# A change to a kernel

A Trainium2 kernel in Tile. Each change is traced through the code before it is run; then its result is given, and at the end why.

## The inputs

From the reference program:

~~~python
D_MODEL = 1024
BATCH = 1
SEQ = 1024
DEPTH = 1
HEAD_DIM = 64
N_FOX_HEADS = 8
N_SB_HEADS = 8
FOX_WIDTH = N_FOX_HEADS * HEAD_DIM
SB_WIDTH = N_SB_HEADS * HEAD_DIM
MIX_WIDTH = FOX_WIDTH + SB_WIDTH
IN_COLS = 3 * FOX_WIDTH + 3 * SB_WIDTH + N_FOX_HEADS
Q_BLOCK = 128
N_MEM = 256
N_MEM_HEADS = 4
MEM_HEAD_DIM = D_MODEL // N_MEM_HEADS
D_FF = ((8 * D_MODEL // 3 + 255) // 256) * 256
CONV_WIDTH = 3
EPS = 1e-6
kernel_name = "hybrid_fox_stickbreak_memxattn_convffn"
_drawn_inputs = setup_inputs
def setup_inputs(seed: int = 0) -> dict:
    key = jax.random.key(seed)
    ks = jax.random.split(key, 24)
    f32 = jnp.float32
    def nrm(k, shape, fan_in):
        return jax.random.normal(k, shape, f32) * (fan_in ** -0.5)
    def gain(k, shape):
        return 1.0 + 0.02 * jax.random.normal(k, shape, f32)
    return {
        "x": jax.random.normal(ks[0], (BATCH, SEQ, D_MODEL), f32),
        "mem": jax.random.normal(ks[1], (BATCH, N_MEM, D_MODEL), f32),
        "attn_norm_g": gain(ks[2], (DEPTH, D_MODEL)),
        "w_in": nrm(ks[3], (DEPTH, D_MODEL, IN_COLS), D_MODEL),
        "b_forget": jnp.linspace(1.0, 6.0, N_FOX_HEADS, dtype=f32)[None, :]
                    + 0.1 * jax.random.normal(ks[4], (DEPTH, N_FOX_HEADS), f32),
        "fox_out_g": gain(ks[5], (DEPTH, FOX_WIDTH)),
        "sb_out_g": gain(ks[6], (DEPTH, SB_WIDTH)),
        "w_out": nrm(ks[7], (DEPTH, MIX_WIDTH, D_MODEL), MIX_WIDTH),
        "xattn_norm_g": gain(ks[8], (DEPTH, D_MODEL)),
        "mem_norm_g": gain(ks[9], (DEPTH, D_MODEL)),
        "w_mq": nrm(ks[10], (DEPTH, D_MODEL, D_MODEL), D_MODEL),
        "w_mkv": nrm(ks[11], (DEPTH, D_MODEL, 2 * D_MODEL), D_MODEL),
        "w_mo": nrm(ks[12], (DEPTH, D_MODEL, D_MODEL), D_MODEL),
        "ffn_norm_g": gain(ks[13], (DEPTH, D_MODEL)),
        "w_up": nrm(ks[14], (DEPTH, D_MODEL, 2 * D_FF), D_MODEL),
        "conv_w": nrm(ks[15], (DEPTH, CONV_WIDTH, 2 * D_FF), CONV_WIDTH),
        "conv_b": 0.02 * jax.random.normal(ks[16], (DEPTH, 2 * D_FF), f32),
        "w_down": nrm(ks[17], (DEPTH, D_FF, D_MODEL), D_FF),
        "final_norm_g": gain(ks[18], (D_MODEL,)),
    }
def setup_inputs(seed=0):
    import zlib
    import numpy as np
    out = dict(_drawn_inputs(seed))
    spreads = {}
    factors = {'attn_norm_g': 2.669,
     'fox_out_g': 5.226,
     'sb_out_g': 5.088,
     'xattn_norm_g': 8.0,
     'mem_norm_g': 8.0,
     'ffn_norm_g': 4.772,
     'conv_b': 4.984,
     'final_norm_g': 2.903}
    for name, (base, spread) in spreads.items():
        noise = np.random.default_rng([zlib.crc32(name.encode()), seed]).standard_normal(out[name].shape)
        drawn = base * np.exp(spread * noise) if base else spread * noise
        out[name] = __import__('jax').numpy.asarray(drawn.astype(out[name].dtype))
    for name, factor in factors.items():
        out[name] = (out[name] * factor).astype(out[name].dtype)
    return out
~~~

## The kernel

This version passes the check below. Parts that the changes do not touch are left out, as marked.

~~~python
from bisect import insort
from contextlib import ExitStack
from heapq import heappop, heappush
import concourse.bass as bass
import concourse.tile as tile
from concourse import mybir
from concourse._compat import with_exitstack
from concourse.masks import make_identity
F32 = mybir.dt.float32
F32R = mybir.dt.float32r
BF16 = mybir.dt.bfloat16
AF = mybir.ActivationFunctionType
# ... lines 13 to 16 left out
P = 128
D = 1024
KC = D // P
S = 1024
TB = S // P
# ... lines 22 to 38 left out
        self.eng, self.length, self.f, self.after = eng, length, f, after
        self.take, self.give, self.at, self.late, self.lock, self.behind, self.seq = take, give, at, late, lock, behind, seq
        self.begin = self.end = None
class Plan:
    def __init__(self, bufs, ahead=None):
        self.bufs, self.steps, self.emitted, self.ahead = dict(bufs), [], 0, ahead
    def add(self, eng, length, f, after=(), take=(), give=(), at=0.0, late=200, lock=False,
            behind=None):
        s = Step(eng, length, f, list(after), list(take), list(give), at, late, lock, behind,
                 len(self.steps))
        self.steps.append(s)
        return s
# ... lines 51 to 60 left out
    def run(self):
# ... lines 62 to 73 left out
        while len(order) < len(left):
# ... lines 75 to 77 left out
            for eng, q in due.items():
                if free[eng] > now:
                    continue
                for n, (_, _, ready, s) in enumerate(q):
# ... lines 82 to 89 left out
                    slow = s.lock and other and locked[other] > now
# ... lines 91 to 93 left out
                    if s.lock:
# ... lines 95 to 98 left out
                    heappush(events, s.end + s.late)
                    for f in followers.get(s.seq, ()):
                        missing[f.seq] -= 1
                        if not missing[f.seq]:
                            insort(due[f.eng], (f.at, f.seq, max(p.end + p.late * (self.ahead is None or p.eng != f.eng) for p in f.after), f))
# ... lines 104 to 114 left out
def hybrid_block(ctx, tc, x, mem, w, wf, pcol, bfg, fing, out):
    nc = tc.nc
    V, A, G, T = nc.vector, nc.scalar, nc.gpsimd, nc.tensor
# ... lines 118 to 147 left out
    def make_w(rp, wp):
        def get(i, eng=G, later=None):
            hi = wp.tile([P, 1024], F32R, tag="whi", name=f"whi{i}")
            lo = wp.tile([P, 1024], F32R, tag="wlo", name=f"wlo{i}")
            for c in (slice(0, 512), slice(512, 1024)):
                raw = rp.tile([P, 512], F32, tag="wraw", name=f"wraw{i}", bufs=3)
                in_turn("load", lambda: nc.sync.dma_start(raw, w[i, :, c]))
                if eng is A:
                    A.activation(hi[:, c], raw, AF.Copy)
                else:
                    in_turn("high", lambda: G.tensor_scalar(out=hi[:, c], in0=raw, scalar1=1.0, scalar2=0.0,
                                                            op0=ALU.mult, op1=ALU.add))
                def low(c=c, raw=raw):
                    in_turn("low", lambda: V.tensor_tensor(lo[:, c], raw, hi[:, c].bitcast(F32), op=ALU.subtract))
                if later is None:
                    low()
                else:
                    later.append(low)
            return hi, lo
# ... lines 167 to 171 left out
    def split(hi, lo, ps, scale):
        if isinstance(scale, float):
            A.activation(hi, ps, AF.Copy, scale=scale)
        else:
            A.activation(hi, ps, AF.Identity, scale=scale)
        V.scalar_tensor_tensor(out=lo, in0=ps, scalar=scale, in1=hi.bitcast(F32),
                               op0=ALU.mult, op1=ALU.subtract)
    def norm_half(src_tiles, gcol, hi, lo, pst, wk, n=4, tags=(("T", 2),), xtag="xn", eng=V, then=()):
# ... lines 180 to 192 left out
        if then:
            last_w["low"] = i_
        for f in then:
            f()
        for kc in range(KC):
# ... lines 198 to 201 left out
            split(hi[kc], lo[kc], pt[:, :n * P], col(gcol + kc))
    ti = 0
    wp = ctx.enter_context(tc.tile_pool(name="wp", bufs=2, reuse_waits="tile"))
    getw = make_w(wp, wp)
    slot_pool = {}
    ta = ctx.enter_context(tc.tile_pool(name="ta", bufs=1, reuse_waits="tile"))
    pad = ctx.enter_context(tc.tile_pool(name="pad", bufs=1, side="right"))
    V.memset(pad.tile([P, 56], F32, name="pad"), 0.0)
    tb_ = ctx.enter_context(tc.tile_pool(name="tb", bufs=1, side="right", reuse_waits="tile"))
    sqp = ctx.enter_context(tc.tile_pool(name="sqp", bufs=1, reuse_waits="tile"))
    slot_pool.update({0: ta, 3: ta, 1: tb_, 2: tb_})
    def slot(k, nm, kc=KC, dt=F32R):
        t = slot_pool[k].tile([P, 4096], dt, tag=f"t{k}", name=nm)
        return t.rearrange("p (k c) -> p k c", k=kc)
    qkp = {"f": ctx.enter_context(tc.tile_pool(name="qkf", bufs=2, reuse_waits="tile"))}
    vp = ctx.enter_context(tc.tile_pool(name="vp", bufs=3, reuse_waits="tile"))
    def slot_list(k, nm, kc=KC):
        t = slot(k, nm, kc)
        return [t[:, i, :] for i in range(kc)]
    def half(k, l, nm):
        return slot_list(k, nm + "h"), slot_list(l, nm + "l")
    def eight(nm, n):
        t = [qkp["f"].tile([P, 1024], F32R, tag=g, name=f"{nm}_{g}{i}", bufs=b)
             for g, b, i in (("q", 2, 0), ("q", 2, 1), ("k1", 2, 0), ("k1", 2, 1), ("k20", 1, 0))]
        v5 = vp.tile([P, 2, 1024], F32R, tag="v", name=nm + "_v0")
        v7 = vp.tile([P, 2, 1024], F32R, tag="v", name=nm + "_v1")
# ... lines 228 to 232 left out
    ps = att.enter_context(tc.tile_pool(name="ps", bufs=2, space=PSUM, reuse_waits="tile"))
    first_w, later = [], []
    hT = [half(0, 1, "h1_0"), half(2, 3, "h1_1")]
    with tc.tile_pool(name="nx", bufs=4, side="right", reuse_waits="tile") as nx:
        for th in range(2):
# ... lines 238 to 263 left out
    sw = att.enter_context(tc.tile_pool(name="sw", bufs=2, reuse_waits="tile"))
    def forget():
# ... lines 266 to 269 left out
        A.activation(wfh, wfr, AF.Copy)
# ... lines 271 to 274 left out
        for th in range(2):
            pf = ps.tile([P, 512], F32, tag="P", name="pf")
# ... lines 277 to 279 left out
            A.activation(fz[:, th * 512:(th + 1) * 512], pf[:8, :], AF.Identity, bias=bf)
        A.activation(fe, fz, AF.Abs)
        A.activation(fe, fe, AF.Exp, scale=-1.0)
        A.activation(fe, fe, AF.Ln, bias=1.0)
        V.tensor_scalar(out=fz, in0=fz, scalar1=-1.0, scalar2=0.0, op0=ALU.mult, op1=ALU.max)
        V.tensor_tensor_scan(out=fc, data0=fz, data1=fe, initial=0.0, op0=ALU.add, op1=ALU.add)
        nc.sync.dma_start(negc_d, fc)
# ... lines 287 to 293 stand in the diff
    def act(n):
        return 45 + n * 0.93
# ... lines 296 to 301 stand in the diff
            t["raw"] = sw.tile([P, 1024], F32, tag="aw", name=f"wraw{i}")
            nc.sync.dma_start(t["raw"], w[i])
        l_ = plan.add(DMA, 1800, load, [d_ for grp in groups[-4:] for d_ in grp.done], ["aw"], at=at, late=1800)
        out_ = []
        for n in range(2):
            tag, bufs = ("tl", NL) if key[1] + n < 2 else ("ost", 2)
            def high(n=n):
                t["hi"].append(sw.tile([P, 512], F32R, tag="pth", name=f"whi{i}", bufs=NT))
                A.activation(t["hi"][n], t["raw"][:, n * 512:(n + 1) * 512], AF.Copy)
            def low(n=n, tag=tag, bufs=bufs):
                t["lo"].append(sw.tile([P, 512], F32R, tag="ptl" if tag == "tl" else tag, name=f"wlo{i}", bufs=bufs))
                V.tensor_tensor(t["lo"][n], t["raw"][:, n * 512:(n + 1) * 512], t["hi"][n].bitcast(F32), op=ALU.subtract)
            h_ = plan.add(ACT, act(512), high, [l_] + chain[3] + out_[-2:-1], ["th"], at=at)
            out_ += [h_, plan.add(DVE, dve(512), low, [h_], [tag], at=at, lock=True)]
        return out_
# ... lines 317 to 325 stand in the diff
                    t["hi"] = wp.tile([P, 1024], F32R, tag="whi", name=f"whi{i}")
                A.activation(t["hi"][:, c], t["raw", n], AF.Copy)
            def low(n=n, c=c):
                if n == 0:
                    t["lo"] = wp.tile([P, 1024], F32R, tag="wlo", name=f"wlo{i}")
# ... lines 331 to 340 stand in the diff
        return [weights[i][a].rearrange("p (k c) -> p k c", k=k) for a in ("hi", "lo")]
    vdone, qkdone, rowdone = {}, {}, {}
    line = []
    def proj_v(pr, wi, pace, ready=None):
        pvs = {}
        def products(tb, k, kc0):
            if k == 0 and kc0 == 0:
                pvs[tb] = ps.tile([P, 512], F32, tag="P", name="pv")
# ... lines 349 to 353 left out
        def high(tb):
            if pr not in vts:
                vts[pr] = [vp.tile([P, TB, 2, 2 * HD], F32R, tag="v", name=f"v{pr}{a}") for a in range(2)]
            p4 = pvs[tb][:, :256].rearrange("p (h d) -> p h d", h=4)
            for a in range(2):
                A.activation(vts[pr][a][:, tb, :, :HD], p4[:, 2 * a:2 * a + 2, :], AF.Copy)
        def low(tb):
# ... lines 361 to 364 left out
        h_ = []
        for tbs in ((0, 1), (2,), (3,), (4,), (5,), (6, 7)):
            for k in range(2):
                for tb in tbs:
                    for kc0 in (0, 2):
                        at = pace(6 * mm(256))
                        last = k == 1 and tb == 7 and kc0 == 2
                        line.append(plan.add(PE, 6 * mm(256), lambda tb=tb, k=k, kc0=kc0: products(tb, k, kc0),
                                             line[-1:] + ready[k], ["P"] * (k == 0 and kc0 == 0),
                                             ["hi", "hi", "lo", "lo"] * last, at=at))
                    if k == 1:
                        x_ = plan.add(ACT, 2 * act(128), lambda tb=tb: high(tb), [line[-1]] + h_,
                                      ["v", "v"] * (tb == 0), at=at - E_LEAD)
                        h_ = [x_]
                        vdone[pr, tb] = plan.add(DVE, 2 * dve(128), lambda tb=tb: low(tb), [x_], [], ["P"], at=at - E_LEAD)
    def proj_qk(kind, pr, wi, pace, ready):
# ... lines 381 to 390 left out
        def high(which, th):
# ... lines 392 to 395 left out
            for a in range(2):
                if which == 0:
                    A.activation(t_["q"][a][r[a], c], pq[r[a], :], AF.Copy, scale=0.125)
                else:
                    A.activation(t_["k1"][a][r[a], c], pq[r[a], :], AF.Copy)
                    A.activation(t_["k1"][a][r[1 - a], c], pq[r[a], :], AF.Copy)
        def low(which, th):
# ... lines 403 to 410 left out
        for which in range(2):
            for th in range(2):
                for kc in range(KC):
                    at = pace(3 * mm(512))
                    line.append(plan.add(PE, 3 * mm(512), lambda which=which, th=th, kc=kc: products(which, th, kc),
                                         line[-1:] + ready[which], ["P"] * (kc == 0),
                                         ["hi", "lo"] * (th == 1 and kc == KC - 1), at=at))
                qkdone[kind, pr, which, th, "read"] = line[-1]
                rows = [rowdone[kind, pr - 1, a, g] for a in range(2) for g in range(2)] if pr else []
                h_ = plan.add(ACT, (2 + 2 * which) * act(512), lambda which=which, th=th: high(which, th), [line[-1]] + rows,
                              at=at - E_LEAD)
                qkdone[kind, pr, which, th] = [plan.add(DVE, 2 * dve(512), lambda which=which, th=th: low(which, th),
                                                        [h_], [], ["P"], at=at - E_LEAD)]
    def proj_mem(wi, pace, ready):
        cell = {}
        def room():
            mk_ = slot(1, "mk")
            mT_ = slot(0, "mT")
            mk.extend([mk_[:, :, a * NMEM:(a + 1) * NMEM] for a in range(2)])
            cell["mT"] = [[mT_[:, kc, a * NMEM:(a + 1) * NMEM] for kc in range(KC)] for a in range(2)]
            nc.sync.dma_start(mT_.rearrange("p k c -> p (k c)").bitcast(F32), mT_d.bitcast(F32))
        moved = plan.add(DMA, 100, room, [qkdone["s", 3, 1, 0, "read"]], at=0, late=8000)
        def keys(c, kc0):
            mT = cell["mT"]
            if kc0 == 0:
                cell["pk", c] = ps.tile([P, 512], F32, tag="P", name="pk")
            wt = parts(wi + c, KC)
            for kc in range(kc0, kc0 + 2):
                mm3(cell["pk", c][:, :NMEM], (wt[0][:, kc, :], wt[1][:, kc, :]), (mT[0][kc], mT[1][kc]),
                    kc == 0, kc == KC - 1)
# ... lines 441 to 455 stand in the diff
            for kc0 in range(0, KC, 2):
                at = pace(6 * mm(256))
                line.append(plan.add(PE, 6 * mm(256), lambda c=c, kc0=kc0: keys(c, kc0),
# ... lines 459 to 464 stand in the diff
                    at = pace(3 * mm(512))
                    line.append(plan.add(PE, 3 * mm(512), lambda nh=nh, kc=kc, mb=mb: vals(nh, kc, mb),
                                         line[-1:] + ready[KC + 4 * nh + kc // 2], ["P", "P"] * (kc == 0 and mb == 0),
# ... lines 468 to 474 stand in the diff
        def __init__(self, kind, pr, a, g, m):
            self.kind, self.pr, self.a, self.g, self.m = kind, pr, a, g, m
            self.rows, self.sp = {}, {}
        def scores(self):
            kind, pr, a, g = self.kind, self.pr, self.a, self.g
            self.done = []
            for j in range(4):
# ... lines 482 to 486 left out
                need = qkdone[kind, pr, 0, g] + sum([qkdone[kind, pr, 1, th] for th in range(g + 1)], [])
                ms = []
                for n, (c0, w_) in enumerate(ch):
                    ms.append(plan.add(PE, 2 * mm(w_), lambda i=i, c_=c_, n=n, c0=c0, w_=w_:
                                       self.score(i, c_, n, c0, w_), need + ms,
                                       ["S"] + [f"p{i}", "fx" if kind == "f" else "aw"] * (n == 0), at=at,
                                       behind=before[0]))
                    before[0] = ms[-1]
                self.last_score = ms[-1]
                if kind == "f":
                    prev = [plan.add(POOL, 250, lambda i=i, c_=c_: self.fox0(i, c_), [negcs[2 * pr + a]["in"]], ["nm"],
                                     at=at - R_STEP, lock=True, behind=before[1])]
                    before[1] = prev[0]
                    for n, (c0, w_) in enumerate(ch):
                        last = n == len(ch) - 1
                        prev = [plan.add(DVE, 100 + dve(w_) + 130 * last + 175 * (last and w_ > P),
                                         lambda i=i, c_=c_, n=n, c0=c0, w_=w_: self.fox1(i, c_, n, c0, w_),
                                         prev + [ms[n]], [],
                                         ["S"] + ["nm"] * last + ["negc"] * (i == 7 and last), at=at)]
# ... lines 506 to 508 left out
                    o_ = plan.add(POOL, 100 + n0 * 1.05, lambda i=i, c_=c_: self.fox3(i, c_), [r_], [], ["fx"], at=at, lock=True)
                    last = e_
                else:
# ... lines 512 to 520 left out
                    o_ = plan.add(POOL, 200 + n0 * 2.3, lambda i=i, c_=c_: self.sb4(i, c_), [s_] + pos, [], ["aw"], at=at,
                                  lock=True)
                    last = ng[-1]
                self.done.append(o_)
# ... lines 525 to 577 left out
        def values(self):
            kind, pr, a, g, m = self.kind, self.pr, self.a, self.g, self.m
            nkb = 4 * g + 4
            t_, h_, l_, o_ = chain
            for kb in range(nkb):
# ... lines 583 to 588 left out
                l_ = [plan.add(DVE, dve(n), lambda kb=kb, n=n: self.low(kb, n), h_ + l_, ["tl"], ["T"], at=at)]
                o_ = [plan.add(PE, 2 * mm(n), lambda kb=kb, n=n: self.apply(kb, n), l_ + o_ + [vdone[pr, kb]],
                               ["O"] * (kb == 0), ["th", "tl"] + ["v"] * (kb == 7 and a == 1), at=at)]
            chain[:] = t_, h_, l_, o_
            e_ = plan.add(ACT, act(512), self.end1, o_, ["ost"] * (a == 0), at=at)
# ... lines 594 to 599 left out
            if not keep:
                z_ = plan.add(DMA, 200, self.end5, [y_], at=at, late=2000)
                stored.setdefault(kind, []).append(z_)
                plan.add(DMA, 0, lambda: None, [z_], [], ["th", "tl"], at=at)
            q_ = plan.add(ACT, act(512), self.end6, [y_], [], ["ost"] * (pr == 0), at=at)
            if pr > 0:
                q_ = plan.add(POOL if pr < 3 else DVE, 1280 if pr < 3 else dve(512), self.end7, [q_], [], ["ost"], at=at,
                              lock=True)
# ... lines 608 to 616 left out
        def high(self, kb, n):
            t = self.sp["th", kb] = sw.tile([P, 512], F32R, tag="pth", name="pth", bufs=NT)
            A.activation(t[:, 512 - n:], self.sp["pt", kb][:, 512 - n:], AF.Copy)
        def low(self, kb, n):
# ... lines 621 to 630 left out
        def end1(self):
# ... lines 632 to 636 left out
            A.activation(self.o[self.a * HD:(self.a + 1) * HD, :], self.po[HD:, :], AF.Copy)
# ... lines 638 to 669 left out
    rsg = [const.tile([P, TB], F32, name=f"rsg{s}") for s in range(2)]
# ... lines 671 to 686 left out
    vts, qks, osts, mk, mv = {}, {}, {}, [], []
# ... lines 688 to 697 left out
        at = spot[0] - 1 + spot[1] / (share[spot[0]] * 1e3)
        spot[1] += length
        return at
    def mixed_first(wi, pace, ready):
        m, xs, x_, moved = {}, {}, {}, {}
        def room(th, k):
            t = slot(k, f"mxf{th}")
            m[th] = [t[:, 4 * a:4 * a + 4, :] for a in range(2)]
        def load(th, a, kc):
            nc.sync.dma_start(m[th][a][:, kc, :].bitcast(F32), mix_d[a][kc][:, th * 512:(th + 1) * 512].bitcast(F32))
        for th, k, after in ((0, 3, [qkdone["s", 3, 1, 1, "read"]]), (1, 0, line[-1:])):
            r_ = plan.add(DMA, 0, lambda th=th, k=k: room(th, k), after, at=0, late=500)
            for kc in range(4):
                moved[th, kc] = [plan.add(DMA, 900, lambda th=th, a=a, kc=kc: load(th, a, kc),
                                          [r_] + stored["f"][th::2], at=0, late=2600) for a in range(2)]
        def load_x(nh, t2):
            rows = slice(t2 * 2 * P, (t2 + 1) * 2 * P)
            xs[nh, t2] = sw.tile([P, D], F32, tag="negc", name="xs", bufs=2).rearrange("p (b c) -> p b c", b=2)
            nc.sync.dma_start(xs[nh, t2], x[rows, nh * 512:(nh + 1) * 512].rearrange("(b p) c -> p b c", p=P))
        def store_x(nh, t2):
            rows = slice(t2 * 2 * P, (t2 + 1) * 2 * P)
            nc.sync.dma_start(x1_d[rows, nh * 512:(nh + 1) * 512].rearrange("(b p) c -> p b c", p=P), xs[nh, t2])
        def products(key, nh, tb, kc):
            if kc == 0:
                xs["pm", nh, tb] = ps.tile([P, 512], F32, tag="P", name="pm")
            wt = weights[key]
            wt = [wt[a][kc % 2] if isinstance(wt[a], list) else wt[a][:, kc % 2 * 512:(kc % 2 + 1) * 512]
                  for a in ("hi", "lo")]
            c = slice(tb % 4 * P, (tb % 4 + 1) * P)
            mm3(xs["pm", nh, tb], [t[:, kc, c] for t in m[tb // 4]], wt, kc == 0, kc == 3)
        def add_x(nh, tb):
            t = xs[nh, tb // 2][:, tb % 2, :]
            V.scalar_tensor_tensor(out=t, in0=xs["pm", nh, tb], scalar=rsg[0][:, tb:tb + 1], in1=t,
                                   op0=ALU.mult, op1=ALU.add)
        keys = [wi + i for i in range(4)]
        for th, nh in ((0, 0), (0, 1), (1, 1), (1, 0)):
            kept = (th, nh) == (0, 1)
            if (th, nh) == (1, 0):
                at = spot[0] - 1 + spot[1] / (share[spot[0]] * 1e3) - W_LEAD - 1
                keys[:2] = [("late", i) for i in range(2)]
                ready[:2] = [prep_late(wi + i, at, keys[i]) for i in range(2)]
            b0 = 4 * th
            for tbs in ((b0, b0 + 1), (b0 + 2, b0 + 3)):
                for tb in tbs:
                    if tb % 2 == 0:
                        x_[nh, tb // 2] = plan.add(DMA, 900, lambda nh=nh, tb=tb: load_x(nh, tb // 2), [], ["negc"],
                                                   at=spot[0] - 2, late=2600)
                for kc, tb in [(2 * k + i, tb) for k in range(2) for tb in tbs for i in range(2)]:
                    at = pace(3 * mm(512))
                    last = tb == b0 + 3 and kc % 2 == 1 and not kept and (th, nh) != (1, 0)
                    key = keys[2 * nh + kc // 2]
                    line.append(plan.add(PE, 3 * mm(512), lambda key=key, nh=nh, tb=tb, kc=kc: products(key, nh, tb, kc),
                                         line[-1:] + ready[2 * nh + kc // 2] + moved[th, kc], ["P"] * (kc == 0),
                                         ["hi", "lo"] * last, at=at))
                    if kc < 3:
                        continue
                    e_ = plan.add(DVE, dve(512), lambda nh=nh, tb=tb: add_x(nh, tb), [line[-1], x_[nh, tb // 2]] + rms[th:th + 1],
                                  [], ["P"], at=at - E_LEAD)
                    if tb % 2 == 1:
                        z_ = plan.add(DMA, 100, lambda nh=nh, tb=tb: store_x(nh, tb // 2), [e_], at=at, late=2000)
                        plan.add(DMA, 0, lambda: None, [z_], [], ["negc"], at=at)
    def load_negc(h, at):
        t = negcs[h] = {}
        def f():
            t["t"] = sw.tile([P, S], F32, tag="negc", name="negc", bufs=2)
            nc.sync.dma_start(t["t"], negc_d[h:h + 1, :].broadcast_to([P, S]))
        t["in"] = plan.add(DMA, 100, f, [], ["negc"], at=at, late=2600 if h else 9000)
# ... lines 765 to 774 left out
    for i in range(2):
        weights[i] = dict(zip(("hi", "lo"), first_w[i]))
# ... lines 777 to 783 left out
    for pr in range(4):
        for n, kind in enumerate(KINDS):
# ... lines 786 to 792 left out
            if pr == 3 and kind == "s":
                room = plan.add(DMA, 0, mixed_room, [rowdone["f", 3, a, 1] for a in range(2)], ["v", "v"], at=28)
                for kc in range(3):
                    for a in range(2):
                        plan.add(DMA, 1800, lambda a=a, kc=kc: nc.sync.dma_start(
                            mixS[a][kc].bitcast(F32), mix_d[a][4 + kc].bitcast(F32)), [room] + stored["s"], at=MIXED)
            for grp in groups[8 * pr + 4 * n:8 * pr + 4 * n + 4]:
                grp.values()
        if pr < 3:
# ... lines 802 to 807 stand in the diff
    order = plan.run()
    ordered = True
    with tc.manual_schedule(engines={ENG.PE, ENG.DVE, ENG.Activation, ENG.Pool, ENG.SP}):
        for f in order:
            f()
    ordered = False
    ti = 44
    def mixed_out(m, nh, evac):
# ... lines 816 to 818 left out
        for tbs in ((0, 1), (2,), (3,), (4,), (5,), (6, 7)):
            pm = {tb: ps.tile([P, 512], F32, tag="P", name="pm") for tb in tbs}
            for k in range(2):
                wt = wt2[k]
                for tb in tbs:
# ... lines 824 to 826 left out
                    if k == 1:
                        evac(tb, slice(nh * 512, (nh + 1) * 512), pm[tb])
# ... lines 829 to 835 left out
    xr = [x1p.tile([P, D], F32, tag=f"xr{tb}", name=f"xr{tb}") for tb in range(TB)]
    mid = ExitStack()
    wk = mid.enter_context(tc.tile_pool(name="wk", bufs=7, reuse_waits="tile"))
    ps = mid.enter_context(tc.tile_pool(name="ps2", bufs=3, space=PSUM, reuse_waits="tile"))
    wrk = mid.enter_context(tc.tile_pool(name="wrk", bufs=1, reuse_waits="tile"))
    waiting = []
# ... lines 842 to 857 left out
    for nh in range(2):
        mixed_out(mixS, nh, evac_second)
    h2 = [half(3, 0, "h2_0"), eight("h2_1", 8)]
    for th in range(2):
# ... lines 862 to 873 left out
                pq = ps.tile([P, 512], F32, tag="P", name="pqm", bufs=3)
# ... lines 875 to 900 left out
    def value_tiles(mb):
        if mb == 0:
# ... lines 903 to 906 left out
    def turn_probs(h, mb):
        pt = ps.tile([P, 512], F32, tag="T", name="ptm", bufs=2)
        for j in range(4):
            T.transpose(pt[:, j * P:(j + 1) * P], probs[h][:, j, mb * P:(mb + 1) * P], ident)
        return pt
    def head_values(c, hl):
        po = ps.tile([P, 512], F32, tag="P", name="pom", bufs=3)
        for mb in range(2):
            mm3(po, (mv[0][:, mb, c * P:(c + 1) * P], mv[1][:, mb, c * P:(c + 1) * P]), hl[mb], mb == 0, mb == 1)
        return po
    add, sub = ALU.add, ALU.subtract
# ... lines 918 to 921 left out
    omw = [slot(k, f"om0{n_}").rearrange("p k c -> p (k c)") for k, n_ in ((3, "h"), (0, "l"))]
    om = [[t[:, c * 512:(c + 1) * 512] for c in range(KC)] for t in omw]
    for h in range(4):
        hl = []
        for mb in range(2):
            pt = turn_probs(h, mb)
            hl.append(value_tiles(mb))
            split(*hl[mb], pt, 1.0)
# ... lines 930 to 935 left out
    mid_plan = Plan({"P": 3, "S": 3, "T": 2, "hi": 0, "lo": 0, "raw": 3, "xn": 3, "m0": 1, "m1": 1}, AHEAD)
    on = mid_plan.add
    MM, ROUND, LOW, SUM, STORE, ADD = 3 * 232, act(512), dve(512), 1300, 700, 6000
# ... lines 939 to 943 left out
        nc.gpsimd.dma_start(dst, src, accum_op=add)
# ... lines 945 to 950 left out
    def values_steps():
        cell, evs, chain_ = {}, [], []
        for h in range(4):
            need = []
            for mb in range(2):
# ... lines 956 to 960 left out
                def low(h=h, mb=mb):
# ... lines 962 to 965 left out
                l_ = on(DVE, LOW, low, [h_], [], ["T"], at=at)
# ... lines 967 to 997 left out
    def weight_steps(i):
        out_ = []
        for n, c in enumerate((lo_, hi_)):
            def load(n=n, c=c):
                wmo[i, "raw", n] = wp.tile([P, 512], F32, tag="wraw", name=f"wraw{to + i}", bufs=3)
                nc.sync.dma_start(wmo[i, "raw", n], w[to + i, :, c])
            def high(n=n, c=c):
                if n == 0:
                    wmo[i] = [wp.tile([P, 1024], F32R, tag="whi", name=f"whi{to + i}")]
                A.activation(wmo[i][0][:, c], wmo[i, "raw", n], AF.Copy)
            def low(n=n, c=c):
                if n == 0:
                    wmo[i].append(wp.tile([P, 1024], F32R, tag="wlo", name=f"wlo{to + i}"))
                V.tensor_tensor(wmo[i][1][:, c], wmo[i, "raw", n], wmo[i][0][:, c].bitcast(F32), op=sub)
            b_ = wmo_steps[-1:] or [[None] * 3]
            at = 6
            l_ = on(DMA, 100, load, [], ["raw"], at=at, late=2600, behind=b_[0][0])
            h_ = on(ACT, ROUND, high, [l_], ["hi"] * (n == 0), at=at, behind=b_[0][1])
            o_ = on(DVE, LOW, low, [h_], ["lo"] * (n == 0), ["raw"], at=at, lock=True, behind=b_[0][2])
            wmo_steps.append([l_, h_, o_])
            out_ += [h_, o_]
# ... lines 1019 to 1021 left out
    for s in range(2):
        for j in range(4):
            for k in range(2):
# ... lines 1025 to 1033 left out
                chain_ = [on(PE, 2 * MM, prod, chain_ + ready_mo[2 * s + k], ["S"] * (k == 0),
                             ["hi", "lo"] * (j == 3), at=at)]
            def evac_u(j=j):
                A.activation(u[j], pmos[0, j], AF.Copy, scale=-1.0)
            def evac_lo(s=s, j=j):
                V.tensor_tensor(xr[j][:, lo_], xr[j][:, lo_], pmos[s, j], op=sub)
            after = chain_
            if s == 0:
                u_steps.append(on(ACT, ROUND, evac_u, chain_, at=at))
                after = u_steps[-1:]
                u_steps[-1].give.append("S")
                accumulate(("u", j), xr[j][:, hi_], u[j], after, 45)
            else:
                lo_steps.append(on(DVE, LOW, evac_lo, after, [], ["S"], at=at))
                accumulate(("ul", j), xr[j][:, lo_], u[j], lo_steps[-1:], 40)
    wr = slot(1, "mow", dt=F32).rearrange("p k c -> p (k c)")
# ... lines 1050 to 1052 left out
    loads = [on(DMA, 100, lambda t=t, i=i: nc.sync.dma_start(t, w[to + i]), at=8 + n / 10, late=9000 + 2300 * n)
# ... lines 1054 to 1057 left out
    t1s = [on(DVE, LOW, tt(V, b11[f], b12[f], b11[f], sub), [loads[f // 2], loads[2 + f // 2]], at=24 + f, lock=True)
           for f in range(4)]
    t3s = [on(DVE, LOW, tt(V, b12[f], b12[f], b22[f], sub), [loads[4 + f // 2], t1s[f]], at=22 + 2.7 * f, lock=True)
           for f in range(4)]
    split_steps = {}
    def mo_steps(k, va, vb, na, nb, tags, at0):
        banks_, chain_ = {}, []
        for f in range(4):
            o = {}
            pool, tg = (wk, ("xn", "xn")) if f % 2 else (wp, ("whi", "wlo"))
            take = ("xn", "xn") if f % 2 else ("hi", "lo")
            need = []
            at = at0 + 2.8 * f
            for m, (v, n_) in enumerate(((va, na), (vb, nb))):
                def high(m=m, v=v, f=f, o=o, pool=pool, tg=tg):
                    o[m] = pairs(pool.tile([P, 1024], F32R, tag=tg[m], name="mo" + "ab"[m]))
                    A.activation(o[m][0], v[f], AF.Copy)
                def low(m=m, v=v, f=f, o=o):
                    V.tensor_tensor(o[m][1], v[f], o[m][0].bitcast(F32), op=sub)
                h_ = on(ACT, ROUND, high, n_[f], [take[m]], at=at - 2)
                l_ = on(DVE, LOW, low, [h_], at=at - 2, lock=True)
                split_steps.setdefault((k, m), []).append(l_)
                need += [h_, l_]
# ... lines 1081 to 1092 left out
    finals = {(j, c): [] for j in range(TB) for c in range(2)}
    def outs(k, j, tag, *parts_, after=()):
        last = [split_steps[k, "out"][j], *after]
# ... lines 1096 to 1104 left out
    u7 = [outs(7, j, "PSTP"[j], ([], add_to(u[j], o7, j)), after=[accs["u", j], accs["ul", j]])[0] for j in range(4)]
# ... lines 1106 to 1110 left out
    for j in range(4):
        def copy(j=j):
            A.activation(a22n12[j], o5[j], AF.Copy)
        c_ = on(ACT, ROUND, copy, [split_steps[5, "out"][j]] + [accs["s4x", i] for i in range(2)], at=outs_at)
        outs(5, j, "STPS"[j], ([(j, 1)], add_to(xr[j][:, hi_], o5, j)), after=[c_])
# ... lines 1116 to 1120 left out
    t2s = [on(DVE, LOW, tt(V, b11[f], b22[f], b11[f], sub), [split_steps[5, 1][f]], at=58 + f, lock=True) for f in range(4)]
    t4s = [on(DVE, LOW, tt(V, b21[f], b21[f], b11[f], sub), [loads[6 + f // 2], t2s[f]], at=58 + f, lock=True)
# ... lines 1123 to 1129 left out
    for j in range(4):
        l_ = outs(6, j, "PSPS"[j], ([(j, 1)], add_to(xr[j][:, hi_], o6, j)), ([], add_to(u[j], o6, j)), after=[u7[j]])
        for n, c in ((1, hi_), (0, lo_)):
            finals[4 + j, n].append(accumulate(("v", j, c.start), xr[4 + j][:, c], u[j], l_, 74))
    o4 = mo_steps(4, a22, b21, [[made["a22", 0, f]] for f in range(4)], [[t_] for t_ in t4s], "PSPS", 75)
    outs_at = 86
    for j in range(4):
        outs(4, j, "PSPS"[j], ([(4 + j, 0)], add_to(xr[4 + j][:, lo_], o4, j)))
        finals[j, 1].append(accs["u", j])
        finals[j, 0].append(accs["ul", j])
    ti = to + 8
    def views(t, n):
        return [t[:, i * 512:(i + 1) * 512] for i in range(n)]
    def retile(k, nm, dt=F32):
        return x1p.tile([P, D], dt, tag=f"xr{k}", name=nm)
    tiles = {}
    def lazy(name, make):
        if name not in tiles:
            tiles[name] = make()
        return tiles[name]
    def b_views(q):
        return lazy(("b", q), lambda: views(slot((3, 0)[q], ("b11", "b21")[q]).rearrange("p k c -> p (k c)"), 8))
    free_b22 = split_steps[3, 1] + t2s
# ... lines 1153 to 1158 left out
    def norm_steps(th, at):
        out_ = []
        ss, rs = ssr[th]
        for j in range(4):
# ... lines 1163 to 1179 left out
            spills[row] = on(DMA, 100, lambda row=row: nc.sync.dma_start(x2_d[row * P:(row + 1) * P, :], xr[row]),
                             finals[row, 0] + finals[row, 1], at=at + j, late=3500)
# ... lines 1182 to 1189 left out
    for kc in range(KC):
        cell = {}
        def turn(kc=kc, cell=cell):
            cell["pt"] = tr(0, kc)
        def plain(kc=kc, cell=cell):
            f1[kc] = views(lazy(("f1", kc // 2), lambda: retile(kc // 2, f"f1{kc // 2}")), 2)[kc % 2]
            A.activation(f1[kc], cell["pt"], AF.Identity, scale=col(C_FFN + kc))
        def high(kc=kc, cell=cell):
            A.activation(b_views(kc // 4)[kc % 4], cell["pt"], AF.Identity, scale=col(C_FFN + kc))
        def low(kc=kc, cell=cell):
            b = b_views(kc // 4)
            V.scalar_tensor_tensor(out=b[4 + kc % 4], in0=cell["pt"], scalar=col(C_FFN + kc),
                                   in1=b[kc % 4].bitcast(F32), op0=ALU.mult, op1=sub)
        at = 80 + 0.5 * kc
        t_ = on(PE, 436, turn, norm0, ["T"], ["xn"] * 4 * (kc == KC - 1), at=at)
        free = [accs["s2", a, i] for a in range(2) for i in range(2)] + [made["s4", f] for f in range(4)]
        h_ = on(ACT, 45 + ROUND, high, [t_] + free, at=at)
        l_ = on(DVE, 650, low, [h_], at=at)
        f_steps[kc] = on(ACT, 45 + ROUND, plain, [t_, l_, spills[kc // 2]], [], ["T"], at=at)
        b_steps[kc] = [h_, l_]
    ops = [{}, {}]
    tmp = []
    def op_tile(e, o):
        def make():
            if o in ("a11", "a12"):
                return pairs(wp.tile([P, 1024], F32R, tag="whi" if o == "a11" else "wlo", name=f"{o}{e}"))
            if e == 0 and o != "s4":
                t = lazy("ops0", lambda: slot(1, "ops").rearrange("p k c -> p (k c)"))
# ... lines 1218 to 1229 left out
    def load_gate(n):
        t = retile((2 * n) % 3, f"wg{n}")
        nc.sync.dma_start(t, w[up0 + 2 * n])
        raws[n] = views(t, 2)
    def load_val(n):
        t = retile((2 * n + 1) % 3, f"wv{n}")
        nc.sync.dma_start(t, w[up0 + 2 * n + 1])
        raws[n] = raws[n] + views(t, 2)
# ... lines 1238 to 1241 left out
    def split_op(dst, src, eng):
        if eng is A:
            last_round[0] = A.activation(dst[0], src, AF.Copy).ins
        else:
            G.tensor_scalar(out=dst[0], in0=src, scalar1=1.0, scalar2=0.0, op0=ALU.mult, op1=ALU.add)
        return V.tensor_tensor(dst[1], src, dst[0].bitcast(F32), op=sub).ins
# ... lines 1248 to 1274 left out
    def first_sum(n, cg):
        A.activation(cg[:, hi_], banks[n, "p1"], AF.Copy)
# ... lines 1277 to 1293 left out
    def high_low(n, o, src, after, at, eng, take=()):
# ... lines 1295 to 1299 left out
        h_ = on(eng, ROUND if eng == ACT else 640, high, after, take, at=at, lock=eng == POOL)
        l_ = on(DVE, LOW, lambda: V.tensor_tensor(ops[n][o][1], src(), ops[n][o][0].bitcast(F32), op=sub), [h_],
# ... lines 1302 to 1325 left out
    tmps = on(DMA, 0, lambda: tmp.extend(wp.tile([P, 512], F32, tag="wraw", name=f"tmp{i}", bufs=3) for i in range(3)),
              mo_raw, ["raw"] * 3, at=60, late=0)
# ... lines 1328 to 1343 left out
            return lazy("t2", lambda: sum([views(qmp.tile([P, 2, 512], F32R, tag=f"qm{a}", name=f"t2{a}{n}")
                                                 .rearrange("p k c -> p (k c)"), 2)
                                           for a in range(2) for n in range(2)], []))[i]
# ... lines 1347 to 1351 left out
        return views(lazy(("t2", k // 2), lambda: retile(6, "t2f0") if k < 2 else
                          wk.tile([P, D], F32, tag="xn", name="t2f1")), 2)[k % 2]
    def t_split(q, k, src, after, at, take=()):
        def high():
            A.activation(t_view(q, k), src(), AF.Copy)
        def low():
            V.tensor_tensor(t_view(q, 4 + k), src(), t_view(q, k).bitcast(F32), op=sub)
        h_ = on(ACT, ROUND, high, after, take, at=at)
# ... lines 1360 to 1371 left out
    for k in range(4):
# ... lines 1373 to 1375 left out
            V.scalar_tensor_tensor(out=t_plain("t2", k), in0=pts[4 + k], scalar=ngain[:, k:k + 1], in1=t_plain("t1", k),
                                   op0=ALU.mult, op1=add)
        def high(k=k):
            A.activation(t_view("b22", k), pts[4 + k], AF.Identity, scale=col(C_FFN + 4 + k))
        def low(k=k):
# ... lines 1381 to 1384 left out
        h_ = on(ACT, 45 + ROUND, high, [x_] + kept, at=92 + k)
# ... lines 1386 to 1423 left out
    for k, op, q, tag, at in (("p5", "s1", "t1", "P", 96), ("p6", "s2", "t2", "S", 99), ("p3", "s4", "b22", "T", 102),
                              ("p7", "s3", "t3", "P", 105), ("p4", "a22", "t4", "S", 108)):
# ... lines 1426 to 1431 left out
    t1, t2, b22, t3, t4 = [[t_view(q, i) for i in range(8)] for q in ("t1", "t2", "b22", "t3", "t4")]
    cv, yg, yv = [retile(4 + i, nm) for i, nm in enumerate(("cv", "yg", "yv"))]
    def conv(y, c, cb):
        A.activation(y, c, AF.Identity, scale=ccol(C_CW + 2 * 2 * NFB + cb), bias=ccol(C_CB + cb))
# ... lines 1436 to 1503 left out
        for l_ in first_loads[:2 * 8]:
# ... lines 1505 to 1529 left out
    def dn_product(fa, fb, held=0, done=None, ready=None, in_order=False):
# ... lines 1531 to 1536 left out
        for f in range(H):
            oa, ob = op_tile("a"), op_tile("b")
            step += 1
            for dst, src in ((oa, fa), (ob, fb)):
                with ExitStack() as behind:
                    for ins in queue:
                        behind.enter_context(tc.issue_after(ins))
                    low = split_op(dst, src(f), A)
# ... lines 1545 to 1563 left out
        for l_ in second_loads[:22]:
# ... lines 1565 to 1569 left out
        A.activation(r1[j], o[j], AF.Copy, scale=-1.0)
    tq = [wp.tile([P, 512], F32, tag="wraw", name=f"tq{i}", bufs=3) for i in range(3)]
# ... lines 1572 to 1655 left out
    for nh in range(2):
# ... lines 1657 to 1659 left out
    for nh in range(2):
# ... lines 1661 to 1678 left out
def kernel(**inputs):
# ... lines 1680 to 1687 left out
    for name, a in laid.items():
        a = _np.ascontiguousarray(a)
        arrays[f"in_{name}_dram"] = a
        args.append(nc.dram_tensor(f"in_{name}_dram", a.shape, _mybir.dt.from_np(a.dtype), kind="ExternalInput").ap())
    args.append(nc.dram_tensor("out_0_dram", (S, D), _mybir.dt.float32, kind="ExternalOutput").ap())
# ... lines 1693 to 1696 left out
~~~

## The check

Each version is built for the chip and then run in the instruction-level simulator with its race detector on. The run must end, and the outputs must be finite and agree with the reference within bounds. A version can fail by a data race, a semaphore race, a deadlock, NaN or inf, wrong values, a read of memory that it has not written, or a refusal by the build. The simulator fills memory that was never written with NaN and refuses most reads of bytes that still belong to an earlier tile. Tile gives a tile its slot at its first write; tiles of one tag take their slots in the order in which the code first writes them, while other ready work may be reordered; a deadlock over slots is found when the kernel is built.

## Change 1, to the kernel above

~~~diff
--- before.py
+++ after.py
@@ -287,7 +287,7 @@
     NT, NL = 4, 3
     R_STEP, T_OFF, T_LEN, W_LEAD, E_LEAD = 0.296, 0.698, 0.645, 1.126, 0.136
     plan = Plan({"P": 2, "S": 3, "T": 2, "O": 1, "th": NT, "tl": NL, "aw": 2, "ost": 2, "fx": 4, "raw": 3, "nm": 2,
-                 "hi": 0, "lo": 0, "negc": 2, "v": 3} | {f"p{i}": 1 for i in range(TB)})
+                 "hi": 0, "lo": 0, "rx": 0, "negc": 2, "v": 3} | {f"p{i}": 1 for i in range(TB)})
     PE, ACT, DVE, POOL, DMA = "PE", "ACT", "DVE", "POOL", "DMA"
     def mm(n):
         return max(120, 40 + n * 0.39)
@@ -296,6 +296,7 @@
     def dve(n):
         return 75 + n * 1.07
     weights, prepared, chain = {}, [], [[], [], [], []]
+    RX, rx, rx_end = range(26, 36), [], []
     def prep_late(i, at, key):
         t = weights[key] = {"hi": [], "lo": []}
         def load():
@@ -317,9 +318,13 @@
     def prep(i, at):
         t = weights[i] = {}
         out_ = []
+        raw = "rx" if i in RX else "raw"
         for n, c in enumerate((slice(0, 512), slice(512, 1024))):
             def load(n=n, c=c):
-                t["raw", n] = wp.tile([P, 512], F32, tag="wraw", name=f"wraw{i}", bufs=3)
+                if raw == "rx":
+                    t["raw", n] = rx[(2 * i + n) % 8]
+                else:
+                    t["raw", n] = wp.tile([P, 512], F32, tag="wraw", name=f"wraw{i}", bufs=3)
                 in_turn("load", lambda: nc.sync.dma_start(t["raw", n], w[i, :, c]))
             def high(n=n, c=c):
                 if n == 0:
@@ -331,10 +336,12 @@
                 in_turn("low", lambda: V.tensor_tensor(t["lo"][:, c], t["raw", n], t["hi"][:, c].bitcast(F32),
                                                        op=ALU.subtract))
             b_ = prepared[-1:] or [[None] * 3]
-            l_ = plan.add(DMA, 900, load, [], ["raw"], at=at, late=1800, behind=b_[0][0])
+            l_ = plan.add(DMA, 900, load, [], [raw], at=at, late=1800, behind=b_[0][0])
             h_ = plan.add(ACT, act(512), high, [l_], ["hi"] * (n == 0), at=at, behind=b_[0][1])
-            o_ = plan.add(DVE, dve(512), low, [h_], ["lo"] * (n == 0), ["raw"], at=at, lock=True, behind=b_[0][2])
+            o_ = plan.add(DVE, dve(512), low, [h_], ["lo"] * (n == 0), [raw], at=at, lock=True, behind=b_[0][2])
             prepared.append([l_, h_, o_])
+            if raw == "rx":
+                rx_end[:] = [o_]
             out_ += [h_, o_]
         return out_
     def parts(i, k):
@@ -441,15 +448,15 @@
         def vals(nh, kc, mb):
             mT = cell["mT"]
             if kc == 0 and mb == 0:
-                if nh == 0:
-                    mv_ = slot(2, "mv", 4)
-                    mv.extend([mv_[:, 2 * a:2 * a + 2, :] for a in range(2)])
                 cell["pv", nh] = [ps.tile([P, 512], F32, tag="P", name="pmv") for _ in range(2)]
             wt = parts(wi + KC + 4 * nh + kc // 2, 2)
             mm3(cell["pv", nh][mb], (mT[0][kc][:, mb * P:(mb + 1) * P], mT[1][kc][:, mb * P:(mb + 1) * P]),
                 (wt[0][:, kc % 2, :], wt[1][:, kc % 2, :]), kc == 0, kc == KC - 1)
-        def hi_lo(o, src, n, at):
-            h_ = plan.add(ACT, act(n), lambda: A.activation(o()[0], src(), AF.Copy), [line[-1]], at=at - E_LEAD)
+        def mv_room():
+            mv_ = slot(2, "mv", 4)
+            mv.extend([mv_[:, 2 * a:2 * a + 2, :] for a in range(2)])
+        def hi_lo(o, src, n, at, after=()):
+            h_ = plan.add(ACT, act(n), lambda: A.activation(o()[0], src(), AF.Copy), [line[-1], *after], at=at - E_LEAD)
             plan.add(DVE, dve(n), lambda: V.tensor_tensor(o()[1], src(), o()[0].bitcast(F32), op=ALU.subtract),
                      [h_], [], ["P"], at=at - E_LEAD)
         for c in range(KC):
@@ -459,6 +466,7 @@
                                      line[-1:] + ready[c] + [moved], ["P"] * (kc0 == 0), ["hi", "lo"] * (kc0 == 6),
                                      at=at))
             hi_lo(lambda c=c: (mk[0][:, c, :], mk[1][:, c, :]), lambda c=c: cell["pk", c][:, :NMEM], NMEM, at)
+        mv_ = [plan.add(DMA, 0, mv_room, rx_end, at=0)]
         for nh in range(2):
             for kc in range(KC):
                 for mb in range(2):
@@ -468,7 +476,7 @@
                                          ["hi", "lo"] * (kc % 2 and mb), at=at))
                     if kc == KC - 1:
                         hi_lo(lambda nh=nh, mb=mb: [mv[a][:, mb, nh * 512:(nh + 1) * 512] for a in range(2)],
-                              lambda nh=nh, mb=mb: cell["pv", nh][mb], 512, at)
+                              lambda nh=nh, mb=mb: cell["pv", nh][mb], 512, at, mv_)
         return moved
     negcs, kindend, before, stored, rms = {}, [], [None, None], {}, []
     class Group:
@@ -802,6 +810,7 @@
             proj_qk("f", pr + 1, wi, pace, ready(2))
             proj_v(pr + 1, wi, pace, ready(2))
         else:
+            plan.add(DMA, 0, lambda: rx.extend(slot(2, "rx", 8, F32)[:, i, :] for i in range(8)), [qkdone["s", 3, 1, 1, "read"]], [], ["rx"] * 8, at=0)
             room.after.append(proj_mem(wi, pace, ready(16)))
             mixed_first(wi, pace, ready(4))
     ENG = mybir.EngineType
~~~

### Trace

1. The hunks, in order.
 - Plan resources: adds `"rx": 0`, a planner count only.
 - New names: `RX = range(26, 36)`, `rx`, `rx_end`.
 - `prep` load: for weights 26 to 35 the raw half is `rx[(2 * i + n) % 8]`, otherwise a `wraw` tile of `wp`.
 - `prep` steps: take and give `raw` or `rx`; `rx_end[:] = [o_]` records the last `low`.
 - `vals`: the creation of the `mv` tile (tag `t2`) moves into `mv_room`; `hi_lo` gains `after`.
 - After the key loop: a step runs `mv_room` after `rx_end`, and the value `hi_lo` calls wait on it.
 - In the `else` branch: a DMA step fills `rx` from `slot(2, "rx", 8, F32)`, after `qkdone["s", 3, 1, 1, "read"]`, giving eight `rx`.

2. Which weights does RX cover? `ti = 44` follows the plan. The last branch calls `ready(16)` and then `ready(4)`, so the memory projection plausibly has weights 24 to 39 and the mix 40 to 43. Keys use 24 to 31 and values 32 to 39. RX is therefore the third key weight to the fourth value weight: ten weights, twenty half loads. The body of `ready` is left out.

3. Planner count of `rx`: it starts at 0, and the new step gives eight. Each load takes one and each `low` gives one back. The first eight loads can go, and the ninth needs the first `low`, which depends on its own load and `high`. Loads follow `prepared[-1]` through `behind`, so weight 26 holds 27 onward but not 24 and 25. The count itself does not stall.

4. Is h1_1 in slot 2 dead by then? `hT = [half(0, 1, "h1_0"), half(2, 3, "h1_1")]` puts its high part in slot 2 and its low part in slot 3. `mixed_first` takes slot 3 after the same `qkdone["s", 3, 1, 1, "read"]`. That key is the last product of the last s-projection over the second half of the tokens. Tile also tracks the accessors of the old tile. This closes on the release of the h1_1 tile, which waits for all its readers.

5. Shapes: `slot` makes `[P, 4096]`, and with `k=8` each `[:, i, :]` is `[P, 512]` of F32, matching `w[i, :, c]` with 512 columns. The ScalarE copy and the VectorE subtract read SBUF F32 as they did from `wraw`. Each operand is legal.

6. How many tiles does the new line make? The line is `rx.extend(slot(2, "rx", 8, F32)[:, i, :] for i in range(8))`. In a generator expression only the outermost iterable, `range(8)`, is evaluated once; the element expression is evaluated on every trip. `slot` has no memo: its body is `t = slot_pool[k].tile([P, 4096], dt, tag=f"t{k}", name=nm)`.
 - Trip i = 0: a new tile R0 of tag `t2`, and `rx[0]` is its columns 0 to 511.
 - Trip i = 4: a new tile R4, and `rx[4]` is its columns 2048 to 2559.
 - Trip i = 7: a new tile R7, and `rx[7]` is its columns 3584 to 4095.
 So `rx` holds views of eight different tiles, not eight views of one. By contrast, `slot_list` calls `slot` once and then slices.

7. How many slots does the tag have? `tb_ = ctx.enter_context(tc.tile_pool(name="tb", bufs=1, side="right", ...))` and `slot_pool.update({... 2: tb_})`, so `t2` has a single slot. R0 to R7 are never live together, although the column ranges they use are disjoint. Each gets the slot at its first write, after the holder's release, and a release waits for every accessor of the holder.

8. The loads by hand, with index `(2 * i + n) % 8`.
 - Weight 26: 52 and 53, so R4 then R5.
 - Weight 27: R6, R7.
 - Weight 28: R0, R1.
 - Weight 29: R2, R3.
 - Weight 30: 60 and 61, so R4, R5 again.
 - Weight 31: R6, R7.
 - Weight 32: R0, R1. Weight 33: R2, R3.
 - Weight 34: 68 and 69, so R4, R5 a third time.
 - Last, weight 35: 70 and 71, so R6, R7.
 First writes come in the order R4, R5, R6, R7, R0, R1, R2, R3.

9. Can R5 ever get the slot? R4 takes it with the load of weight 26, half 0. R5's first write is the next load, weight 26, half 1. It needs R4 released. R4's accessors include the loads, copies and subtracts of weight 30 half 0 and weight 34 half 0. Those loads are issued by `nc.sync.dma_start` on the same engine, SP. The planner orders them after weight 26's second half through `behind=b_[0][0]`, and `in_turn("load", ...)` is called in that emitted order. The schedule is manual for `ENG.SP`, so the emitted order is kept. Hence R5's load waits for R4's release, R4's release waits for the load of weight 30, and that load stands behind R5's load on SP. This is a cycle.

10. Could the planner's order break it? Its `rx` count believes in eight independent buffers, so it spaces nothing for the single slot. Even another order of first writes would need all three uses of R4 before R5 is written, against the `behind` chain. The cycle does not depend on timing.

11. The moved `mv`: `proj_mem(wi, pace, ready(16))` evaluates `ready` first. If it preps its weights there, `rx_end` holds the second `low` of weight 35, and `plan.add` copies that list. `mv_room` then runs after that `low`, and only the value `hi_lo` steps write `mv`. Their ScalarE writes wait on `mv_`, and `mv` is filled by `mv_room` before any `o()` is called. VectorE's subtract follows its `h_`. No read before write is visible here, though the code would sit behind the cycle.

12. Weights 36 onward return to `wraw`, whose three buffers are balanced by `raw` takes and gives. Nothing new arises there.

13. Forecast: the only fault found is the eight tiles on the one-slot tag `t2`, with the first of them used again after the second is due. Nothing is read in a wrong order beforehand. The cycle is certain on every schedule and is met when the slots are resolved at build. The expected failure is a deadlock.

Verdict before the run: it deadlocks (chance of passing: 4 in 100).

### Result

The version deadlocked.

~~~text
DeadlockException: Deadlock detected!
Tile rx_6264 (needed by I-6381, InstDMACopy from kernel.py::328) is waiting for a slot of tag 't2' of pool 'tb' (bufs=1); all of that tag's slots are held by rx_6263.
If the tiles on a line above must be live at the same time, raise bufs= for their tag or give some of them another tag.
  line 1702, in kernel: with _tile.TileContext(nc, schedule_with_timeline_sim=True) as tc:
~~~

## Trying a fix

Steps 6 to 9 found this fault. The message's rx_6264, needed by the DMA copy I-6381 at line 328, fits R5; rx_6263, the holder, fits R4; tag t2 of pool tb has bufs=1. A repair can call slot once and slice that single tile.

~~~diff
--- before.py
+++ after.py
@@ -811,5 +811,8 @@
             proj_v(pr + 1, wi, pace, ready(2))
         else:
-            plan.add(DMA, 0, lambda: rx.extend(slot(2, "rx", 8, F32)[:, i, :] for i in range(8)), [qkdone["s", 3, 1, 1, "read"]], [], ["rx"] * 8, at=0)
+            def rx_room():
+                rx_ = slot(2, "rx", 8, F32)
+                rx.extend([rx_[:, i, :] for i in range(8)])
+            plan.add(DMA, 0, rx_room, [qkdone["s", 3, 1, 1, "read"]], [], ["rx"] * 8, at=0)
             room.after.append(proj_mem(wi, pace, ready(16)))
             mixed_first(wi, pace, ready(4))
~~~

One tile now holds t2 from the first rx load until the last subtract of weight 35, so no load waits for another rx tile. Each reuse of a view waits for readers eight loads back, which the ordered gives put first. The tile's size is unchanged. The remaining risk is the handover to mv, which rests on the likely reading that ready preps its weights before rx_end is taken. That risk looks small. Chance of passing: 88 in 100.

The patched version passed the check.

The pass confirms that making one tile cures the fault for the check; the patched version was not run on a chip. The sharing of eight views and the later `mv_room` stay. The handover to `mv` passed along with the rest, but no run tested it alone. The forecast guessed, and said so, that `ready` preps its weights before `rx_end` is taken.

## Why change 1 failed

The deciding rule is Tile's: a tile takes its slot at its first write and gives it up only after its last use, so tiles of a one-slot tag can follow one another only if each is finished with before the next is first written. Here R4 is still to be loaded again for weights 30 and 34 when R5 is first written. Before the change each half load made its own `wraw` tile, used it once and never came back to it. That tag has `bufs=3`, and the planner's count `"raw": 3` matches it.

On a chip. The build stops while the instructions are being ordered, so no program exists and nothing reaches a chip.

The trace in hindsight. The forecast before the run was right. Step 6 decided it, by seeing that `slot` is evaluated on every trip; step 7 gave the single slot, and steps 8 and 9 gave the reuse that closes the cycle. These four hold. The results agree with step 3: the `rx` count is balanced, which did not prevent a slot cycle and is sound once there is one tile. Steps 2 and 11 lean on the left-out body of `ready`. The build of the failing version stopped before step 11 could be tried; the patched version ran with `mv_room` as the change places it and passed, which agrees with that step without testing it alone.

To carry over. When a change hands out buffers through a comprehension or generator, check whether the tile call sits in the element expression, and compare the number of tiles made with the `bufs` of their tag and with the order in which they are reused.
